# A change to a kernel

A Trainium2 kernel in Tile. Each change is traced through the code before it is run; then its result is given, and at the end why.

## The inputs

From the reference program:

~~~python
D_MODEL = 1024
BATCH = 1
SEQ = 1024
DEPTH = 2
DEC_BATCH = 8
DEC_SEQ = 8
PAST_LEN = 256
PAGE_SIZE = 128
N_A_LAYERS = DEPTH // 2
N_B_LAYERS = DEPTH - N_A_LAYERS
SSM_GROUP = 16
N_GROUPS = D_MODEL // SSM_GROUP
SSM_STATE = 64
SSM_CHUNK = 128
DT_MIN = 1e-3
DT_MAX = 1e-1
N_HEADS = 8
HEAD_DIM = 64
V_DIM = 2 * HEAD_DIM
QK_WIDTH = N_HEADS * 2 * HEAD_DIM
V_WIDTH = N_HEADS * V_DIM
D_FF = 2816
CONV_W = 3
Q_BLOCK = 128
NORM_EPS = 1e-6
kernel_name = 'yoco_s5_diffattn_convffn_step'
~~~

The reference program's inputs, by name, type and shape:

~~~text
x_prompt: float32 [1, 1024, 1024]
x_sample: float32 [8, 8, 1024]
state_ssm_re: float32 [1, 8, 64, 64]
state_ssm_im: float32 [1, 8, 64, 64]
state_conv: float32 [2, 8, 2, 5632]
cache_k: float32 [20, 128, 8, 128]
cache_v: float32 [20, 128, 8, 128]
page_table: int32 [8, 2]
a_pre_g: float32 [1, 1024]
a_post_g: float32 [1, 1024]
ssm_lam_re: float32 [1, 64, 64]
ssm_lam_im: float32 [1, 64, 64]
ssm_log_dt: float32 [1, 64]
ssm_b_re: float32 [1, 64, 64, 16]
ssm_b_im: float32 [1, 64, 64, 16]
ssm_c_re: float32 [1, 64, 16, 64]
ssm_c_im: float32 [1, 64, 16, 64]
ssm_d: float32 [1, 1024]
glu_w: float32 [1, 1024, 2048]
kv_norm_g: float32 [1024]
w_k: float32 [1024, 1024]
w_v: float32 [1024, 1024]
b_pre_g: float32 [1, 1024]
b_post_g: float32 [1, 1024]
w_q: float32 [1, 1024, 1024]
lam_q1: float32 [1, 64]
lam_k1: float32 [1, 64]
lam_q2: float32 [1, 64]
lam_k2: float32 [1, 64]
sub_g: float32 [1, 128]
w_o: float32 [1, 1024, 1024]
f_pre_g: float32 [2, 1024]
f_post_g: float32 [2, 1024]
w_up: float32 [2, 1024, 5632]
conv_w: float32 [2, 3, 5632]
conv_b: float32 [2, 5632]
w_down: float32 [2, 2816, 1024]
~~~

## The kernel

This version passes the check below. Parts that the changes do not touch are left out, as marked.

~~~python
import math
from contextlib import ExitStack
import concourse.bass as bass
import concourse.tile as tile
from concourse import mybir
from concourse.bass import ds, ts
from concourse.masks import make_identity
from concourse._compat import with_exitstack
F32 = mybir.dt.float32
BF16 = mybir.dt.bfloat16
F32R = mybir.dt.float32r
I32 = mybir.dt.int32
AF = mybir.ActivationFunctionType
ALU = mybir.AluOpType
AX = mybir.AxisListType
PSUM = bass.MemoryType.PSUM
DRAM = bass.MemoryType.DRAM
P = 128
D = 1024
KT = D // P
SEQ = 1024
NB = 8
NQ = 8
TS = NB * NQ
T = SEQ + TS
NTT = SEQ // P
G = 64
C = 16
S = 64
L = 8
NCH = SEQ // L
NU = NCH + NB
FF = 2816
F2 = 2 * FF
NF = FF // P
NH = 8
HD = 64
VD = 128
PAST = 256
EPS = 1e-6
LAM_INIT = 0.8 - 0.6 * math.exp(-0.3 * 1)
MAGIC = 12582912.0
RSQ_MAGIC = float(0x5F3759DF - (1 << 22) - (1 << 30))
TWO_PI = 6.283185
HALF_PI = 1.5707963
TG = SEQ + 10 * NB
def bc(ap, axis, n):
    a = ap.unsqueeze(axis)
    shp = list(a.shape)
    shp[axis] = n
    return a.broadcast_to(shp)
def consts():
    import numpy as np
    r = np.arange(P)
    h, j, q = r // 16, (r // 8) % 2, r % 8
    rows = np.stack([8.0 * 2.0 ** -(h + 1.0), q, j == 0, j == 1], axis=1).astype(np.float32)
    sel = ((h * NQ + q)[:, None] == np.arange(NH * NQ)[None, :]).astype(np.float32)
    return {"c_rows": rows, "c_sel": sel}
@with_exitstack
def trunk_kernel(ctx, tc, I, O):
    nc = tc.nc
    V = nc.vector
    A = nc.scalar
    PE = nc.tensor
    GP = nc.gpsimd
    uid = [0]
    def nm(s):
        uid[0] += 1
        return f"{s}_{uid[0]}"
    cpool = ctx.enter_context(tc.tile_pool(name="cpool", bufs=1))
    pspool = ctx.enter_context(tc.tile_pool(name="pspool", bufs=1, space=PSUM))
    dpool = ctx.enter_context(tc.tile_pool(name="dpool", bufs=1, space=DRAM))
    xpool = ctx.enter_context(tc.tile_pool(name="xpool", bufs=1, side="right"))
    def psum(tag="mm"):
        return pspool.tile([P, 512], F32, tag=tag, name=nm(tag), bufs=5 if tag == "mm" else 3)
    def psum_t():
        return psum("tr")
    def ctile(shape, tag, dtype=F32):
        return cpool.tile(shape, dtype, tag=tag, name=tag)
    ident = ctile([P, P], "ident")
    make_identity(nc, ident)
    halfpi = ctile([P, 1], "halfpi")
    V.memset(halfpi, HALF_PI)
    x1d = dpool.tile([T, D], F32, tag="x1d", name="x1d")
    zsd = dpool.tile([24, 96, P], F32, tag="zsd", name="zsd")
    def flat(t, n=512):
        return t[:, 0:n]
    def rstd_from(pool, ss, n, parts, tag, n_mean=D, bufs=None):
        kw = {"bufs": bufs} if bufs else {}
        v = pool.tile([P, n], F32, tag=tag + "v", name=nm("rv"), **kw)
        s = pool.tile([P, n], F32, tag=tag + "s", name=nm("rs"), **kw)
        r = pool.tile([P, n], F32, tag=tag + "r", name=nm("rr"), **kw)
        p = slice(0, parts)
        V.tensor_scalar(v[p], ss, -0.5 / n_mean, -0.5 * EPS, op0=ALU.mult, op1=ALU.add)
        V.tensor_scalar(r[p].bitcast(I32), v[p].bitcast(I32), -0.5, RSQ_MAGIC, op0=ALU.mult, op1=ALU.add)
        for _ in range(3):
            if n == 1:
                V.scalar_tensor_tensor(s[p], r[p], r[p], v[p], op0=ALU.mult, op1=ALU.mult)
            else:
                V.tensor_tensor(s[p], r[p], r[p], ALU.mult)
                V.tensor_tensor(s[p], s[p], v[p], ALU.mult)
            V.scalar_tensor_tensor(r[p], s[p], 1.5, r[p], op0=ALU.add, op1=ALU.mult)
        return r
    xh = xpool.tile([P, KT, T], F32R, tag="xT_hi", name="xT_hi")
    xl = xpool.tile([P, KT, T], F32R, tag="xT_lo", name="xT_lo")
    def split_evac(hi_ap, lo_ap, ps_ap, scale=None):
        if scale is None:
            A.copy(hi_ap, ps_ap)
            V.tensor_tensor(lo_ap, ps_ap, hi_ap.bitcast(F32), ALU.subtract)
        else:
            A.mul(hi_ap, ps_ap, scale)
            V.scalar_tensor_tensor(lo_ap, ps_ap, scale, hi_ap.bitcast(F32), op0=ALU.mult, op1=ALU.subtract)
    def pexp(pool, out, x, shape, tag):
        def pt(shp, t, dtype=F32):
            return pool.tile(shp, dtype, tag=t, name=nm(t))
        xc = pt(shape, tag + "xc")
        n = pt(shape, tag + "n")
        f = pt(shape, tag + "f")
        q = pt(shape, tag + "q")
        p2 = pt(shape, tag + "p2", I32)
        V.tensor_scalar(xc, x, -87.0, 88.0, op0=ALU.max, op1=ALU.min)
        V.tensor_scalar(n, xc, 1.4426950408889634, MAGIC, op0=ALU.mult, op1=ALU.add)
        V.tensor_scalar(n, n, MAGIC, None, op0=ALU.subtract)
        V.scalar_tensor_tensor(f, n, -0.693359375, xc, op0=ALU.mult, op1=ALU.add)
        V.scalar_tensor_tensor(f, n, 2.1219444005469058e-4, f, op0=ALU.mult, op1=ALU.add)
        V.tensor_scalar(q, f, 1.0 / 5040, None, op0=ALU.mult)
        for cf in (1.0 / 720, 1.0 / 120, 1.0 / 24, 1.0 / 6, 0.5, 1.0):
            V.scalar_tensor_tensor(q, q, cf, f, op0=ALU.add, op1=ALU.mult)
        V.tensor_scalar(p2, n, 127.0, 8388608.0, op0=ALU.add, op1=ALU.mult)
        V.scalar_tensor_tensor(out, q, 1.0, p2.bitcast(F32), op0=ALU.add, op1=ALU.mult)
    def s5(then):
        with ExitStack() as c5:
            c5l = ExitStack()
            small = c5.enter_context(tc.tile_pool(name="s5small", bufs=1, side="right"))
            keep = c5l.enter_context(tc.tile_pool(name="s5keep", bufs=1))
            def kt_(shape, tag):
                return (keep if tag in ("Dt", "Yt") else small).tile(shape, F32, tag=tag, name=tag)
            xp = I["x_prompt"][0].rearrange("(k j) d -> k j d", j=L)
            xq = I["x_sample"]
            xsd = dpool.tile([TS, D], F32, tag="xsd", name="xsd")
            def smp(w):
                gw = P // NB * C
                return xsd[:, w * gw : (w + 1) * gw].rearrange("(b j) (g c) -> g b j c", j=L, c=C)
# ... lines 144 to 150 left out
            PH = kt_([P, 4, 8], "PH")
# ... lines 152 to 158 left out
            with tc.tile_pool(name="s5prep", bufs=1, reuse_waits="tile") as pr:
                def pt(shape, tag, dtype=F32):
                    return pr.tile(shape, dtype, tag=tag, name=tag)
# ... lines 162 to 176 left out
                xj = [pr.tile([P, D], F32, tag="xj", name=nm("xj"), bufs=4) for _ in range(4)]
# ... lines 178 to 185 left out
                s1 = pt([TS, 1], "s1")
                A.activation(sq[0:TS], xs, AF.Square, accum_out=s1)
                ss = pt([P, L], "ss")
                for j in range(L):
                    if j >= 4:
                        xj.append(pr.tile([P, D], F32, tag="xj", name=nm("xj"), bufs=4))
                        nc.sync.dma_start(xj[j], xp[:, j])
                    A.activation(sq, xj[j], AF.Square, accum_out=ss[:, j : j + 1])
                for s, h_ in enumerate(("state_ssm_re", "state_ssm_im")):
                    nc.sync.dma_start(ht[:, :, s, :], I[h_][0].rearrange("(q b) g p -> (b g) q p", b=2))
                r = rstd_from(pr, s1, 1, TS, "r1")
                A.mul(xs, xs, r[0:TS])
                nc.sync.dma_start(xsd, xs)
# ... lines 199 to 211 left out
                V.tensor_scalar(th, li, dt_, None, op0=ALU.mult)
                ph = pt([G, S], "ph")
                tn = pt([G, S], "tn")
                V.tensor_scalar(tn, th, 0.15915494309189535, MAGIC, op0=ALU.mult, op1=ALU.add)
                V.tensor_scalar(tn, tn, MAGIC, None, op0=ALU.subtract)
                V.scalar_tensor_tensor(ph, tn, -6.28125, th, op0=ALU.mult, op1=ALU.add)
                V.scalar_tensor_tensor(ph, tn, -1.9353071795864769e-3, ph, op0=ALU.mult, op1=ALU.add)
                V.tensor_scalar(ph, ph, 0.15915494309189535, None, op0=ALU.mult)
                Tm = pt([G, 10, S], "Tm")
                Tn = pt([G, 10, S], "Tn")
                ph8 = pt([G, S], "ph8")
                t8 = pt([G, S], "t8")
                GP.tensor_tensor(Tm[:, 0:9], bc(ph, 1, 9), bc(mv, 2, S), ALU.mult)
                V.tensor_scalar(t8, ph, 8.0, None, op0=ALU.mult)
                V.tensor_scalar(ph8, t8, MAGIC, None, op0=ALU.add)
                V.tensor_scalar(ph8, ph8, MAGIC, None, op0=ALU.subtract)
# ... lines 228 to 243 left out
                R = pt([G, 10, S], "R")
# ... lines 245 to 281 left out
                NT = pt([G, 4, L, 2, S], "NT")
# ... lines 283 to 301 left out
                EX = pt([G, 4, 2, S], "EX")
                for h in range(2):
# ... lines 304 to 306 left out
                    GP.tensor_copy(EX[:, 3, h], ph8[q])
                r = rstd_from(pr, ss, L, P, "r")
                GP.tensor_copy(rs, r)
                btv = bt.rearrange("g s p c -> g (s p) c")
# ... lines 311 to 359 left out
            bp = c5l.enter_context(tc.tile_pool(name="s5blk", bufs=2, reuse_waits="tile"))
            up = c5l.enter_context(tc.tile_pool(name="s5unit", bufs=2, reuse_waits="tile"))
            BG = 8
            NBK = G // BG
            NE = NCH + 1
# ... lines 365 to 367 left out
            def bt_(tag, bufs=None):
                return bp.tile([P, BG, P], F32, tag=tag, name=nm(tag), **({"bufs": bufs} if bufs else {}))
            M1s = [bt_(f"M1{i}", 1) for i in range(2)]
            Rs = [up.tile([P, 3, NE], F32, tag=f"R{i}", name=f"R{i}", bufs=1) for i in range(3)]
# ... lines 372 to 403 left out
            def load(b):
                zk = bp.tile([P, L, P], F32, tag="zk", name=nm("zk"), bufs=3)
                nc.sync.dma_start(zk, xp[:, :, b * P : (b + 1) * P])
                blocks[b] = [zk]
            def scale(b):
                xg = bt_("xg")
                zk = blocks[b][0]
                blocks[b].append(xg)
                for j in range(L):
                    A.mul(v4(xg)[:, :, j], zk[:, j].rearrange("p (g c) -> p g c", c=C), rs[:, j : j + 1])
                    if j % 4 == 3:
                        yield
            def tables(b):
                gs = slice(b * BG, (b + 1) * BG)
                def tb(w):
                    return Dt[:, w, :, gs].rearrange("p j g -> p g j").unsqueeze(3).broadcast_to([P, BG, L, C])
                def yb(w):
                    return Yt[:, w, gs].unsqueeze(2).broadcast_to([P, BG, L, C])
# ... lines 422 to 437 left out
            def lags(b):
# ... lines 439 to 448 left out
                dd = bp.tile([C, BG, C], F32, tag="dd", name=nm("dd"), bufs=1)
# ... lines 450 to 454 left out
            def ut(tag, w=P, bufs=2):
                return up.tile([P, 3, w], F32, tag=tag, name=nm(tag), bufs=bufs)
# ... lines 457 to 476 left out
            def states(k):
                b, u0, nu = units[k]
                U, M2, za = live[k]
                ps, pw = psum(), psum()
                for i in range(nu):
                    PE.matmul(ps[:, i * NU : (i + 1) * NU], M2[:, i, 0:P], U[:, i], start=True, stop=True)
                for i in range(nu):
                    PE.matmul(pw[:, i * P : (i + 1) * P], M2[:, i, 64 : 64 + P], U[:, i, NB:NU], start=True, stop=True)
                live[k] = U, za, ps, pw
            def factors(k):
                g0, nu = units[k][0] * BG + units[k][1], units[k][2]
                A.copy(Rs[k % 3][:, 0:nu, 1:NCH], bc(r8[:, g0 : g0 + nu], 2, NCH - 1))
            def scan(k):
                b, u0, nu = units[k]
                U, za, ps, pw = live[k]
                R = Rs[k % 3]
# ... lines 493 to 503 left out
                E = ut("E", NE)
# ... lines 505 to 510 left out
            def out(k):
                b, u0, nu = units[k]
                zk, xg, gn, cl, cw = blocks[b]
                M1 = M1s[b % 2]
                U, cE, sE = live.pop(k)
                g0 = b * BG + u0
                ps = psum()
                for i in range(nu):
                    o = ps[:, i * P : (i + 1) * P]
                    PE.matmul(o, U[:, i, NB:NU], M1[:, u0 + i], start=True, stop=False)
                    PE.matmul(o, cE[:, i], cl[:, u0 + i], start=False, stop=False)
                    PE.matmul(o, sE[:, i], cw[:, u0 + i], start=False, stop=True)
                pq = ps[:, 3 * P : 4 * P]
                for i in range(nu):
                    PE.matmul(pq[32 * i : 32 * i + 32, 0:P], U[:, i, 0:32], M1[:, u0 + i], start=True, stop=False,
                              skip_group_check=True)
                for i in range(nu):
                    PE.matmul(pq[32 * i : 32 * i + NB, 0:P], G0[:, :, g0 + i], cl[:, u0 + i],
                              start=False, stop=True, skip_group_check=True)
                live[k] = ps
            def gelu(k):
                b, u0, nu = units[k]
                zk, ps = blocks[b][0], live.pop(k)
                A.activation(zk[:, :, u0 * C : (u0 + nu) * C].rearrange("p t (u c) -> p u t c", c=C),
                             ps[:, 0 : nu * P].rearrange("p (u t c) -> p u t c", t=L, c=C),
                             AF.Gelu_apprx_tanh)
                zs = up.tile([P, P], F32, tag="zs", name=nm("zs"))
                A.activation(zs[0 : 32 * nu], ps[0 : 32 * nu, 3 * P : 4 * P], AF.Gelu_apprx_tanh)
                nc.sync.dma_start(zsd[k, 0 : 32 * nu], zs[0 : 32 * nu])
            def z_out(b):
                zk = blocks.pop(b)[0]
                pz = [psum_t(), psum()]
                for jh in range(2):
# ... lines 544 to 557 left out
                def run(*gs):
                    for g in gs:
                        next(g, None)
# ... lines 561 to 644 left out
    wstack = ExitStack()
    pools = {}
    ORDER = [NTT] + list(range(NTT))
    ORDER_U = [0, 3, 1, 4, 2, 5, 6, NTT, 7]
    ORDER_O = [NTT, 0, 3, 1, 4, 2, 5, 6, 7]
    def open_w():
        pools["w"] = wstack.enter_context(tc.tile_pool(name="wpool", bufs=1, reuse_waits="tile"))
    def open_dense():
        if "w" not in pools:
            open_w()
        pools["ph"] = wstack.enter_context(tc.tile_pool(name="phase", bufs=1, reuse_waits="tile"))
    def close_dense():
        wstack.close()
        pools.clear()
    NWX = 11
    def wslot(name, dtype=F32):
        c = pools["wc"] = (pools.get("wc", -1) + 1) % NWX
        return pools["w"].tile([P, 1024], dtype, tag=f"wx{c}", name=nm(name), bufs=1)
    def load_w(parts, gains=None):
        wp = pools["w"]
        raw = wp.tile([P, 1024], F32, tag="raw", name=nm("raw"), bufs=2)
        hi, lo = wslot("whi", F32R), wslot("wlo", F32R)
        for view, src in parts:
            nc.sync.dma_start(view(raw), src)
        if gains is not None:
            n = gains.shape[1]
            rv = raw.rearrange("p (n w) -> p n w", n=n)
            GP.tensor_tensor(rv, rv, bc(gains, 2, 1024 // n), ALU.mult)
        A.copy(hi, raw)
        V.tensor_tensor(lo, raw, hi.bitcast(F32), ALU.subtract)
        return hi, lo
    NACC, NGR = 14, 5
    def slot(tag, shape=None, dtype=F32):
        al = {"gx": "acc", "post": "acc", "junk": "gr"}
        shp, bufs = {"acc": ([P, 2 + SEQ + NB * 10], NACC), "gx": ([P, 4, 2 * P], NACC), "gr": ([P, 512], NGR),
                     "xr": ([P, D], 2), "junk": ([P, D], NGR), "post": ([P, D], NACC),
                     "cvo": ([P, 4, 18], 2), "cpar": ([P, 2 * NF, 20], 1), "ss": ([P, 1], 4)}[tag]
        tag = al.get(tag, tag)
        return pools["ph"].tile(shape or shp, dtype, tag=tag, name=nm(tag), bufs=bufs)
    def mm3(out, lh, ll, rh, rl, start, stop, skip=False):
        kw = {"skip_group_check": True} if skip else {}
        PE.matmul(out, lh, rh, start=start, stop=False, **kw)
        PE.matmul(out, lh, rl, start=False, stop=False, **kw)
        PE.matmul(out, ll, rh, start=False, stop=stop, **kw)
    def tokens(tt):
        return (tt * P, P) if tt < NTT else (SEQ, TS)
    def row_bcast(src):
        t = slot("post")
        nc.sync.dma_start(t, src.partition_broadcast(P))
        return t
    def square_sum(y, n):
        junk = slot("junk", dtype=BF16)
        ss = slot("ss")
        A.activation(junk[0:n], y, AF.Square, accum_out=ss[0:n])
        return ss[0:n]
    def rms_rstd(t, n):
        return rstd_from(pools["ph"], square_sum(t, n), 1, n, "n1", bufs=4)
    def tail_a(y, tt, post, xsrc, xdst, last=False):
        t0, n = tokens(tt)
        xr = slot("xr")
        nc.sync.dma_start(xr[0:n], xsrc(tt))
        halves = (slice(512, D), slice(0, 512)) if last else (slice(0, D),)
        ss = square_sum(y, n)
        for hs in halves:
            V.tensor_tensor(y[:, hs], y[:, hs], post[0:n, hs], ALU.mult)
        r = rstd_from(pools["ph"], ss, 1, n, "n1", bufs=4)
        for hs in halves:
            V.scalar_tensor_tensor(y[:, hs], y[:, hs], r[0:n], xr[0:n, hs], op0=ALU.mult, op1=ALU.add)
            nc.sync.dma_start(xdst(tt)[:, hs], y[:, hs])
    def tail_n(y, tt, gain=None):
        n = tokens(tt)[1]
        r = rms_rstd(y, n)
        if gain is None:
            A.mul(y, y, r[0:n])
        else:
            V.scalar_tensor_tensor(y, y, r[0:n], gain[0:n], op0=ALU.mult, op1=ALU.mult)
    def transposed(y, n):
        ps = psum_t()
        m = y.shape[1] // P
        for c in range(m):
            PE.transpose(ps[:, c * n : (c + 1) * n], y[:, c * P : (c + 1) * P], ident[0:n, 0:n])
        return ps[:, 0 : m * n].rearrange("p (c t) -> p c t", c=m)
    def tail_b(y, tt, scale=None):
        t0, n = tokens(tt)
        for h in range(2):
            split_evac(xh[:, 4 * h : 4 * h + 4, t0 : t0 + n], xl[:, 4 * h : 4 * h + 4, t0 : t0 + n],
                       transposed(y[:, 512 * h : 512 * h + 512], n), scale)
    HT = 384
    class Combos:
        def __init__(self):
            self.tiles = [slot("acc", [P, 3, HT], F32R) for _ in range(8)]
        def view(self, s, part, kt, n=1):
            t, a = divmod(4 * s + kt, 3)
            return self.tiles[4 * part + t][:, a : a + n]
        def rhs(self, s, kt):
            return [self.view(s, part, kt)[:, 0] for part in range(2)]
        def store(self, s, t, c0):
            k = 0
            while k < 4:
                n = min(3 - (4 * s + k) % 3, 4 - k)
                hi, lo = [self.view(s, part, k, n)[:, :, c0 : c0 + P] for part in range(2)]
                split_evac(hi, lo, t[:, k : k + n])
                k += n
        def pair(self, ya, yb, tt):
            t0 = tt * P
# ... lines 750 to 760 left out
    class Tail:
        def __init__(self):
            self.n, self.q, self.combos, self.gain, self.lag = [], [], None, None, 2
        def add(self, y, tt, *a):
            tail_a(y, tt, *a)
            self.norm()
            self.n.append((y, tt))
            if len(self.q) > self.lag:
                self.pop()
        def norm(self):
            for a in self.n:
                tail_n(*a, self.gain)
            self.q += self.n
            self.n = []
        def pop(self):
            if self.q:
                y, tt = self.q.pop(0)
                if self.combos and HT <= tt * P < 2 * HT:
                    self.combos.pair(self.first, y, tt)
                else:
                    tail_b(y, tt)
                    self.first = y
    tail = Tail()
    def x_in(tt):
        t0, n = tokens(tt)
        return I["x_prompt"][0, t0 : t0 + n] if tt < NTT else I["x_sample"].rearrange("b q d -> (b q) d")
    def x_out(tt):
        t0, n = tokens(tt)
        return O["y_prompt"][0, t0 : t0 + n] if tt < NTT else O["y_sample"].rearrange("b q d -> (b q) d")
    def x_scr(buf):
        def f(tt):
            t0, n = tokens(tt)
            return buf[t0 : t0 + n]
        return f
    def sample_pair(t=None):
        t = slot("gx", [P, KT, 2 * TS], F32R) if t is None else t
        A.copy(t[:, :, 0:TS], xh[:, :, SEQ:T].bitcast(F32))
        V.tensor_copy(t[:, :, TS : 2 * TS], xl[:, :, SEQ:T].bitcast(F32))
        return t
    def tok_mm(tt, units, xsx):
        t0, n = tokens(tt)
        ps = psum()
        for kt in range(KT):
            wh, wl = (u[:, kt % 2] for u in units[kt // 2])
            if n == P:
                mm3(ps, xh[:, kt, t0 : t0 + n], xl[:, kt, t0 : t0 + n], wh, wl, kt == 0, kt == KT - 1)
            else:
                PE.matmul(ps, xsx[:, kt], wh, start=kt == 0, stop=False)
                PE.matmul(ps, xsx[:, kt], wl, start=False, stop=kt == KT - 1)
        return ps
    def half_units(wsrc, half, gains=lambda k2: None):
        wv = wsrc.rearrange("(kt p) f -> p kt f", p=P)
        u3 = lambda t: t.rearrange("p (k f) -> p k f", f=512)
        hs = slice(half * 512, half * 512 + 512)
        units = []
        for k2 in range(KT // 2):
            hi, lo = load_w([(u3, wv[:, 2 * k2 : 2 * k2 + 2, hs])], gains(k2))
            units.append((u3(hi), u3(lo)))
        return units
    def fold_sample(dst, ps, t=None):
        t = slot("gr") if t is None else t
        A.copy(t[0:TS], ps[TS : 2 * TS])
        V.tensor_tensor(dst, ps[0:TS], t[0:TS], ALU.add)
    def glu_units(q):
        wv = I["glu_w"][0].rearrange("(kt p) f -> p kt f", p=P)
        u4 = lambda t: t.rearrange("p (k s f) -> p k s f", k=2, s=2)
        u3 = lambda t: t.rearrange("p (k f) -> p k f", k=2)
        us = []
        for k2 in range(KT // 2):
            hi, lo = load_w([(lambda r, s=s: u4(r)[:, :, s],
                              wv[:, 2 * k2 : 2 * k2 + 2, s * D + q * 256 : s * D + (q + 1) * 256])
                             for s in range(2)])
            us.append((u3(hi), u3(lo)))
        return us
    def glu(ws):
        zt = slot("acc")[0:TS, 0:D]
        zv = zt.rearrange("r (b g c) -> r b g c", g=8, c=16)
        for u in range(3):
            for j in range(min(3, 8 - 3 * u)):
                zs = zsd.rearrange("(b u) r w -> u r b w", u=3)[u, 32 * j : 32 * j + NB]
                nc.sync.dma_start(zv[:, :, 3 * u + j], zs.rearrange("s b (t c) -> (s t) b c", c=16))
        post = row_bcast(I["a_post_g"][0])
        tail.gain = row_bcast(I["f_pre_g"][0])
        ao = {}
        for q in range(4):
            if q:
                ws = glu_units(q)
            qs_ = slice(q * 256, (q + 1) * 256)
            for tt in ORDER_U:
                n = tokens(tt)[1]
                if q == 0:
                    ao[tt] = slot("acc")
                    if tt == ORDER_U[4]:
                        tail_b(zt, NTT)
                        xsx = sample_pair()
                ps = tok_mm(tt, ws, None if n == P else xsx)
                if n < P:
                    g = slot("gr")[0:n]
                    fold_sample(g, ps)
                else:
                    g = ps
                sg = slot("gr")
                A.activation(sg[0:n, 0:256], g[:, 256:512], AF.Sigmoid)
                V.tensor_tensor(ao[tt][0:n, qs_], g[:, 0:256], sg[0:n, 0:256], ALU.mult)
                if q == 3:
                    if tt == 0:
                        tail.combos = Combos()
                    y = ao[tt][0:n, 0:D]
                    tail.add(y, tt, post, x_in, x_scr(x1d))
            if q == 0:
                conv_params(0)
                lam_column(cpool)
        tail.norm()
    NPAR = 20
    NCV = 18
    LORD = (NTT, 0, 2, 4, 6)
    def conv_params(i):
        cpar = slot("cpar")
        pools["cpar"] = cpar
        for q in range(6):
            fq = min(8, 2 * NF - 8 * q)
            fs = slice(q * 8 * P, (q * 8 + fq) * P)
            rows = slot("xr")
            nc.sync.dma_start(rows[0:3, 0 : fq * P], I["conv_w"][i, :, fs])
            nc.sync.dma_start(rows[3:4, 0 : fq * P], I["conv_b"][i : i + 1, fs])
            nc.sync.dma_start(rows[4:NPAR, 0 : fq * P],
                                I["state_conv"][i].rearrange("b r f -> (b r) f")[:, fs])
            ps = psum_t()
            for f in range(fq):
                PE.transpose(ps[:, f * NPAR : (f + 1) * NPAR], rows[0:NPAR, f * P : (f + 1) * P],
                             ident[0:NPAR, 0:NPAR])
            V.tensor_copy(cpar[:, q * 8 : q * 8 + fq], ps[:, 0 : fq * NPAR].rearrange("p (f r) -> p f r", r=NPAR))
    def ffn_up(i, down):
        cp = pools["cpar"]
        tail.gain = None
        wv = I["w_up"][i].rearrange("(kt p) f -> p kt f", p=P)
        u3 = lambda t: t.rearrange("p (k f) -> p k f", f=P)
        st, cvos = {}, {}
        cb = tail.combos
        def inputs(f):
            raws, hbs = [], []
            for s in range(2):
                raw = pools["w"].tile([P, 1024], F32, tag="raw", name=nm("raw"), bufs=2)
# ... lines 904 to 918 left out
            for s in range(2):
                hb = slot("acc")
                hs = hb[:, 2 + SEQ :].rearrange("p (b r) -> p b r", r=10)
                GP.memset(hb[:, 0:2], 0.0)
                GP.tensor_copy(hs[:, :, 0:2], cp[:, s * NF + f, 4:NPAR].rearrange("p (b r) -> p b r", r=2))
                hbs.append(hb)
            st[f] = ws, hbs, []
        def prod(ps, w, k0, rhs, start):
            for k in range(4):
                rh, rl = rhs(k)
                mm3(ps[:, 0:HT], w[0][:, k0 + k], w[1][:, k0 + k], rh, rl, start and k == 0, k == 3, True)
        def x(k0, t0):
            return lambda k: (xh[:, k0 + k, t0 : t0 + HT], xl[:, k0 + k, t0 : t0 + HT])
        NAHEAD = 1
        def first(f):
# ... lines 934 to 940 left out
            if f < NAHEAD:
                prod(p1, wg, 4, x(4, 0), False)
                A.copy(hg[:, lo], v1)
                yield
            prod(p2, w12, 4, lambda k: cb.rhs(0, k), True)
            V.tensor_tensor(u2, v2, m1, ALU.add)
            prod(p3, w12, 0, x(0, HT), True)
            prod(p2, w34, 0, lambda k: cb.rhs(1, k), False)
            V.tensor_tensor(u3_, v2, m1, ALU.add)
            V.tensor_tensor(u3_, v3, u3_, ALU.add)
            if f >= NAHEAD:
                prod(p1, wg, 4, x(4, 0), False)
                A.copy(hg[:, lo], v1)
            prod(p3, w34, 4, x(4, HT), False)
            V.tensor_tensor(u2, v3, u2, ALU.add)
            yield
            prod(p2, wv_, 4, lambda k: cb.rhs(2, k), False)
            V.tensor_tensor(m1, v2, m1, ALU.add)
            yield
        def rest(f, s):
            ws, hbs, _ = st[f]
            hi, lo = ws[3 * s]
            hb = hbs[s]
            n0, wd = 2 * HT, T - 2 * HT
            hs = hb[:, 2 + SEQ :].rearrange("p (b r) -> p b r", r=10)
            ps = psum()
            for kt in range(KT):
                mm3(ps[:, 0:wd], hi[:, kt], lo[:, kt], xh[:, kt, n0:T], xl[:, kt, n0:T], kt == 0, kt == KT - 1)
            wp = SEQ - n0
            A.copy(hb[:, 2 + n0 : 2 + SEQ], ps[:, 0:wp])
            A.copy(hs[:, :, 2:10], ps[:, wp:wd].rearrange("p (b q) -> p b q", q=NQ))
        def conv(f, s):
            _, hbs, hcs = st[f]
# ... lines 974 to 977 left out
            hb = hbs[s]
            hs = hb[:, 2 + SEQ :].rearrange("p (b r) -> p b r", r=10)
            hc = slot("acc")[:, 0:TG]
            A.activation(hc, hb[:, 2 : 2 + TG], AF.Identity, bias=cp[:, ft, 3:4], scale=cp[:, ft, 2:3])
# ... lines 982 to 985 left out
            GP.tensor_copy(co[:, 0:2], hb[:, SEQ : SEQ + 2])
            GP.tensor_copy(co[:, 2:NCV].rearrange("p (b r) -> p b r", r=2), hs[:, :, 8:10])
            if s == 0:
                A.activation(hc, hc, AF.Gelu_apprx_tanh)
            hcs.append(hc)
        def outputs(f):
            hcs = st.pop(f)[2]
            V.tensor_tensor(hcs[1], hcs[0], hcs[1], ALU.mult)
            nc.sync.dma_start(gd[f, :, 0:TG], hcs[1])
            if f % 2 == 1:
                cvo = cvos.pop(f - 1)
                ps = psum_t()
                for j in range(4):
# ... lines 999 to 1008 left out
        for _ in range(3):
            next(g)
            tail.pop()
        while tail.q:
            tail.pop()
        for s in range(2):
            rest(0, s)
# ... lines 1016 to 1026 left out
    class Down:
        WOP = ("b11", "t1", "t2", "b21", "b22", "t3", "t4")
        AOP = {"b11": 0, "b21": 1, "t4": 2, "t1": 3, "t2": 4, "t3": 5, "b22": 6}
# ... lines 1030 to 1044 left out
        def weights(self, c):
# ... lines 1046 to 1053 left out
            for e in range(2):
                raw = [pools["w"].tile([P, 1024], F32, tag="raw", name=nm("raw"), bufs=2) for _ in range(2)]
# ... lines 1056 to 1075 left out
        def load(self, c, n=99):
            if c < len(self.plan):
                if c not in self.loads:
                    self.loads[c] = self.weights(c)
                for _ in range(n):
                    if next(self.loads[c], 0) == 0:
                        break
        def piece(self):
            self.np = (self.np + 1) % 10
            return self.pc[self.np] if self.np < 7 else slot("acc", dtype=F32R)[:, 0:896]
        def upto(self, k):
            while self.staged <= min(k, len(self.steps) - 1):
                self.stage(self.staged)
                self.staged += 1
        def stage(self, k):
            c, tt = self.steps[k]
            kind, f0, nf = self.plan[c]
            t0, n = tokens(tt)
            if kind == "p" or tt == NTT:
                w = n if tt < NTT else 10 * NB
# ... lines 1096 to 1133 left out
        def begin(self):
            self.load(0)
            self.upto(1)
    def ffn_down(dn, i, xsrc, xdst, norm):
        acc = {}
        post = [None]
        nch = len(dn.plan)
        def done(tt):
            n = tokens(tt)[1]
            y = acc[tt][0:n, 0:D]
            if n < P:
                u = slot("xr")
                A.copy(u[0:n], acc[tt][n : 2 * n, 0:D])
                V.tensor_tensor(y, y, u[0:n], ALU.add)
            if norm:
                tail.add(y, tt, post[0], xsrc, xdst)
            else:
                tail_a(y, tt, post[0], xsrc, xdst, tt == NTT - 1)
        def plain(k, c, tt):
            kind, f0, nf = dn.plan[c]
            n = tokens(tt)[1]
            if c == 0:
                acc[tt] = slot("acc")
            gx, ws = dn.gx.pop(k), dn.ws[c]
            pa = [psum(), psum()]
            for f in range(nf):
# ... lines 1160 to 1175 left out
        def add(tt, h, ps):
            a = acc[tt][:, h * 512 : (h + 1) * 512]
            V.tensor_tensor(a, ps, a, ALU.add)
        def sample(k, c):
            gx, ws = dn.gx.pop(k), dn.ws[c]
            def prod(ps, o, w, start):
                for e in range(2):
                    for j in range(2):
                        PE.matmul(ps, gx[:, 2 * e + o, 0 : 2 * TS], ws[e, w][j], start=start and e + j == 0,
                                  stop=e + j == 2, skip_group_check=True)
# ... lines 1186 to 1188 left out
            prod(p2, 0, "t1", True)
            prod(p2, 1, "b22", False)
            add(NTT, 1, p2)
            prod(p1, 1, "b21", False)
            add(NTT, 0, p1)
        def pair(k, c, ta):
            gx, ws = dn.gx.pop(k), dn.ws[c]
            def prod(ps, w, start):
                for e in range(2):
                    (ah, al), (wh, wl) = gx[e], ws[e, w]
                    o = dn.AOP[w]
                    mm3(ps, ah[:, o], al[:, o], wh, wl, start and e == 0, e == 1, True)
# ... lines 1201 to 1207 left out
            yield
            prod(p1, "t2", False)
            add(ta, 1, p1)
            yield
# ... lines 1212 to 1214 left out
            yield
            prod(p2, "b22", False)
            add(ta, 1, p2)
            yield
# ... lines 1219 to 1225 left out
        def flush():
            while rest:
                g, cn = rest.pop()
                next(g)
                dn.load(cn, 1)
        def finish():
            while ends:
                done(ends.pop(0))
        for k, (c, tt) in enumerate(dn.steps):
# ... lines 1235 to 1270 left out
    def lam_column(lp):
# ... lines 1272 to 1275 left out
        pr_ = lp.tile([P, 2], F32, tag="lpr", name="lpr")
# ... lines 1277 to 1283 left out
        e = lp.tile([P, 2], F32, tag="le", name="le")
# ... lines 1285 to 1290 left out
    NK = PAST + NQ
    class Samples:
        def __init__(self, pool):
            self.pool = pool
            t = self.t = lambda shape, tag, bufs=1: pool.tile(shape, F32, tag=tag, name=nm(tag), bufs=bufs)
# ... lines 1296 to 1311 left out
            self.pgt = pool.tile([1, NB * 2], I32, tag="pgt", name="pgt", bufs=1)
# ... lines 1313 to 1329 left out
        def new_keys(self):
            ks = slot("acc")[0:TS, 0:D]
            nc.sync.dma_start(ks, kd[SEQ:T])
            self.ksT = slot("cpar", [P, NH, TS])
            ps = psum_t()
            for h in range(NH):
                PE.transpose(ps[:, h * TS : (h + 1) * TS], ks[:, h * P : (h + 1) * P], ident[0:TS, 0:TS])
            V.tensor_copy(self.ksT, ps.rearrange("p (h t) -> p h t", t=TS))
        def page(self, cache, b, n):
            t = slot("acc")
            pg = nc.sync.value_load(self.pgt[0:1, 2 * b + n : 2 * b + n + 1], min_val=0,
                                    max_val=I["cache_k"].shape[0] - 1)
            nc.sync.dma_start(t[:, 0:D], I[cache][ds(pg, 1)].rearrange("o p h e -> (o p) (h e)"))
            return t
# ... lines 1344 to 1357 left out
        def scores(self, b):
            kT = self.kT.pop(b)
            ps = psum()
            for hp in range(2):
# ... lines 1362 to 1367 left out
            V.tensor_scalar(mx, mx, -1.0, None, op0=ALU.mult)
            A.activation(st, st, AF.Exp, bias=mx, accum_out=sl)
            V.reciprocal(sl, sl)
            V.tensor_tensor(sl, sl, self.rc, ALU.mult)
# ... lines 1372 to 1374 left out
        def weights(self, b):
            st, cb = self.st.pop(b)
            ps = psum_t()
            for n in range(3):
                w = min(P, NK - n * P)
                PE.matmul(ps[0:w, n * TS : (n + 1) * TS], st[:, n * P : n * P + w], cb, start=True, stop=True)
            if b % 4 == 0:
                self.wt = slot("xr", [P, 4, 3, TS])
            wt = self.wt[:, b % 4]
            A.copy(wt[:, 0:2], ps[:, 0 : 2 * TS].rearrange("p (n t) -> p n t", t=TS))
            A.copy(wt[0:NQ, 2], ps[0:NQ, 2 * TS : 3 * TS])
            self.w[b] = wt
        def values(self, b):
            wt = self.w.pop(b)
            vp = [self.page("cache_v", b, n) for n in range(2)] + [slot("acc")]
            nc.sync.dma_start(vp[2][0:NQ, 0:D], vd[SEQ + b * NQ : SEQ + (b + 1) * NQ])
# ... lines 1391 to 1399 left out
            ob, sq = self.obs[b % 4], self.sq
            ss = self.t([P, 2], "oss", 2)
            pv = ps[:, 0 : 2 * VD].rearrange("p (g e) -> p g e", e=VD)
            A.copy(ob, pv)
            for g in range(2):
                A.activation(sq, ob[:, g], AF.Square, accum_out=ss[:, g : g + 1])
            r = rstd_from(self.pool, ss, 2, P, "nos", n_mean=VD, bufs=2)
            V.tensor_tensor(ob, ob, bc(r, 2, VD), ALU.mult)
            dst = od[SEQ + b * NQ : SEQ + (b + 1) * NQ].rearrange("q (g c e) -> q g c e", g=2, c=4)
            for c in range(4):
                nc.sync.dma_start(dst[:, :, c], ob[40 * c : 40 * c + NQ])
    def kv_proj(sa):
# ... lines 1412 to 1421 left out
        def q_steps():
            for half in range(2):
                ps = psum()
                for k2 in range(KT // 2):
                    raw = pools["w"].tile([P, 1024], F32, tag="raw", name=nm("raw"), bufs=2)
# ... lines 1427 to 1430 left out
                    for i in range(2):
                        kt = 2 * k2 + i
                        PE.matmul(ps, xsq[:, kt], u3(hi)[:, i], start=kt == 0, stop=False, skip_group_check=True)
                        PE.matmul(ps, xsq[:, kt], u3(lo)[:, i], start=False, stop=kt == KT - 1, skip_group_check=True)
                fold_sample(qtok[half], ps)
            sa.queries(qtok)
        qs = q_steps()
        for wname, oname, scr in (("w_k", "k", kd), ("w_v", "v", vd)):
            op = O[oname + "_prompt"][0].rearrange("t h e -> t (h e)")
            os_ = O[oname + "_sample"].rearrange("b q h e -> (b q) (h e)")
            for half in range(2):
                ws = half_units(I[wname], half, kvg)
                hs = slice(half * 512, half * 512 + 512)
                for tt in ORDER:
                    t0, n = tokens(tt)
                    ps = tok_mm(tt, ws, xsx)
                    o = slot("gr")
                    if n == P:
                        A.copy(o, ps)
                    else:
                        fold_sample(o[0:n], ps)
                    nc.sync.dma_start(scr[t0 : t0 + n, hs], o[0:n])
                    nc.sync.dma_start(op[t0 : t0 + n, hs] if tt < NTT else os_[:, hs], o[0:n])
                    tail.pop()
                    if oname == "k" and (9 * half + ORDER.index(tt)) % 2 == 1:
                        next(qs, None)
# ... lines 1457 to 1474 left out
    def attention():
        with ExitStack() as ca:
            ap1 = ca.enter_context(tc.tile_pool(name="att1", bufs=1, reuse_waits="tile"))
            ap = ca.enter_context(tc.tile_pool(name="att", bufs=1, reuse_waits="tile"))
            def at(shape, tag, bufs=1, dtype=F32, pool=None):
                return (pool or ap).tile(shape, dtype, tag=tag, name=nm(tag), bufs=bufs)
            wq = I["w_q"][0].rearrange("(kt p) f -> p kt f", p=P)
            heads = {}
            QY = (1, 3, 5)
            def bias(h):
                tb = at([P, SEQ], "tb", 2, pool=ap1)
                if h == 0:
                    GP.iota(tb, pattern=[[4, SEQ]], base=-4 * (SEQ - P), channel_multiplier=-4,
                            allow_small_or_imprecise_dtypes=True)
                    GP.affine_select(tb[:, SEQ - P :], tb[:, SEQ - P :], pattern=[[-1, P]], compare_op=ALU.is_ge,
                                     fill=-1e32, base=0, channel_multiplier=1)
                else:
                    GP.tensor_scalar(tb, heads[h - 1]["tb"], 0.5, None, op0=ALU.mult)
                return tb
            def values_in(h):
                v = heads[h]["v"] = at([P, NTT, VD], f"v{h % 2}")
                (nc.sync if h else GP).dma_start(v, vd[0:SEQ, h * P : (h + 1) * P].rearrange("(n p) e -> p n e", p=P))
            def prep(h):
                hc = slice(h * P, (h + 1) * P)
                H = heads[h] = {}
# ... lines 1500 to 1543 left out
            def row_in(tt):
                t0, n = tokens(tt)
                e = D if tt == NTT else D - 2 * P
                rows[tt] = at([P, D], ("kr", "row")[tt % 2])
                nc.sync.dma_start(rows[tt][0:n, 0:e], od[t0 : t0 + n, 0:e])
            def row_T(tt):
                t = rows.pop(tt)
                if tt < NTT:
                    for h in (NH - 2, NH - 1):
                        A.copy(t[:, h * P : (h + 1) * P], heads[h]["oh"][:, tt])
                tail_b(t[0 : tokens(tt)[1]], tt, sgc)
            us = []
            def o_weights(k2):
                wv = I["w_o"][0].rearrange("(kt p) f -> p kt f", p=P)
                tags = (("qwh", "qwl"), ("kh00", "kh10"), ("kl00", "kl10"), ("qx00", "qx10"))[k2]
                raw = at([P, 2, 512], "qraw")
                hi, lo = [at([P, 2, 512], t, 1, F32R) for t in tags]
                nc.sync.dma_start(raw, wv[:, 2 * k2 : 2 * k2 + 2, 0:512])
                A.copy(hi, raw)
                (GP if k2 < OWG else V).tensor_tensor(lo, raw, hi.bitcast(F32), ALU.subtract)
                us.append((hi, lo))
            def o_half(tt, us, xsx):
                t0, n = tokens(tt)
                ps = tok_mm(tt, us, xsx)
                o = at([P, 512], "oo", 2)
                if n == P:
                    A.copy(o, ps)
                else:
                    fold_sample(o[0:n], ps, at([P, 512], "oo", 2))
                (GP if tt in OL else nc.scalar).dma_start(yod[t0 : t0 + n], o[0:n])
            def stage_a(h, i):
                H = heads[h]
# ... lines 1576 to 1578 left out
                S_ = [at([P, SEQ], f"S{j}", 4) for j in range(2)]
                for j in range(2):
                    for c in range(nch):
# ... lines 1582 to 1584 left out
                        qt = H["qx"][j][:, i * P : (i + 1) * P]
                        PE.matmul(ps[:, 0:w], qt, H["kh"][j][:, k0 : k0 + w], start=True, stop=False)
                        PE.matmul(ps[:, 0:w], qt, H["kl"][j][:, k0 : k0 + w], start=False, stop=True)
                        b0 = (NTT - 1 - i) * P + k0
                        V.tensor_tensor_reduce(S_[j][:, k0 : k0 + w], ps[:, 0:w], H["tb"][:, b0 : b0 + w],
                                               0.125, -3e38, ALU.add, ALU.max, mx[:, j, c : c + 1])
                V.tensor_reduce(sm, mx[:, :, 0:nch], AX.X, ALU.max, negate=True)
                for j in range(2):
                    A.activation(S_[j][:, 0:nk], S_[j][:, 0:nk], AF.Exp, bias=sm[:, j : j + 1],
                                 accum_out=sl[:, j : j + 1])
                return S_, sl
            def stage_b(h, i, S_, sl, mid=None):
                H = heads[h]
# ... lines 1598 to 1604 left out
                for kb0 in range(0, i + 1, 4):
# ... lines 1606 to 1610 left out
                    A.copy(wt[:, 0:nb], ps[:, 0 : nb * P].rearrange("p (b q) -> p b q", q=P))
                    if mid is not None and kb0 == 0:
                        mid()
                    for b in range(nb):
# ... lines 1615 to 1618 left out
                oj = at([P, VD], "oj", 2, BF16)
                A.activation(oj, oh, AF.Square, accum_out=H["ss"][:, i : i + 1])
                if h == NH - 1:
                    r = rstd_from(ap, H["ss"][:, i : i + 1], 1, P, "n1", n_mean=VD, bufs=2)
                    V.tensor_scalar(oh, oh, r, None, op0=ALU.mult)
                elif i == QORD[-1]:
                    r = rstd_from(ap, H["ss"], NTT, P, "no", n_mean=VD)
                    V.tensor_tensor(H["oh"], H["oh"], bc(r, 2, VD), ALU.mult)
                    if h < NH - 2:
# ... lines 1628 to 1631 left out
            LA = 3
            OL = (0,)
            OWG = 4
            OWN = (-3, -2, -1, 0)
            STEPS = [0, 1, 1, 2, 2, 3, 3, 4, 4, 4]
            steps = {}
            QORD = [0, 1, 2, 3, 4, 5, 6, 7]
            items = [(h, QORD[i] if h < NH - 1 else NTT - 1 - i) for h in range(NH) for i in range(NTT)]
            live = {}
            for n in range(-LA, len(items)):
# ... lines 1642 to 1656 left out
                if n % NTT == 0:
                    heads[h]["ss"] = at([P, NTT], "sso", 2)
                    heads[h]["oh"] = at([P, NTT, VD], "oh", 2)
                if n == (NH - 1) * NTT:
                    row_in(NTT)
                    row_in(NTT - 1)
                if h < NH - 1:
                    stage_b(h, i, *live.pop(n))
                elif i == NTT - 1:
                    row_T(NTT)
                    row_in(i - 1)
                    stage_b(h, i, *live.pop(n))
                else:
                    def mid():
                        if i == NTT - 2:
                            o_half(NTT, us, sample_pair(at([P, KT, 2 * TS], "v0", 1, F32R)))
                        else:
                            o_half(i + 2, us, None)
                    stage_b(h, i, *live.pop(n), mid)
                    row_T(i + 1)
                    if i:
                        row_in(i - 1)
            o_half(1, us, None)
            row_T(0)
            o_half(0, us, None)
    def o_proj():
        ws = half_units(I["w_o"][0], 1)
        post = row_bcast(I["b_post_g"][0])
        tail.gain, tail.lag = row_bcast(I["f_pre_g"][1]), 1
        conv_params(1)
        xsx = sample_pair()
        for tt in ORDER_O:
            if tt == 0:
                tail.combos = Combos()
            t0, n = tokens(tt)
            y = slot("acc")
            nc.sync.dma_start(y[0:n, 0:512], yod[t0 : t0 + n])
            ps = tok_mm(tt, ws, xsx)
            if n == P:
                A.copy(y[:, 512:D], ps)
            else:
                fold_sample(y[0:n, 512:D], ps)
            tail.add(y[0:n, 0:D], tt, post, x_scr(x2d), x_scr(x3d))
        tail.norm()
    dtile = lambda name, shape: dpool.tile(shape, F32, tag=name, name=name)
    x2d = dtile("x2d", [T, D])
    gd = dtile("gd", [NF, P, TG])
    x3d = dtile("x3d", [T, D])
    kd = dtile("kd", [T, D])
    vd = dtile("vd", [T, D])
    od = dtile("od", [T, D])
    yod = dtile("yod", [T, 512])
    kvgc = ctile([P, KT], "kvg")
    bpgc = ctile([P, KT], "bpg")
    nlam = ctile([P, 1], "nlam")
    sgc = ctile([P, 1], "sgc")
    first = {}
    def glu_first():
        open_w()
        first["ws"] = glu_units(0)
    s5(glu_first)
    open_dense()
    glu(first["ws"])
    down = Down(0)
    ffn_up(0, down)
    ffn_down(down, 0, x_scr(x1d), x_scr(x2d), True)
    with tc.tile_pool(name="satt", bufs=1, reuse_waits="tile") as sp:
        kv_proj(Samples(sp))
    close_dense()
    attention()
    open_dense()
    o_proj()
    down = Down(1)
    ffn_up(1, down)
    ffn_down(down, 1, x_scr(x3d), x_out, False)
    close_dense()
_INS = ["x_prompt", "x_sample", "state_ssm_re", "state_ssm_im", "state_conv", "cache_k", "cache_v", "page_table",
# ... lines 1734 to 1736 left out
_OUTS = [("y_prompt", (1, SEQ, D)), ("y_sample", (NB, NQ, D)), ("ssm_re_prompt", (1, 1, G, S)),
# ... lines 1738 to 1740 left out
def kernel(**inputs):
    import numpy as np
    import concourse.bacc as bacc
    from concourse.bass_utils import run_bass_kernel_spmd
    nc = bacc.Bacc("TRN2", target_bir_lowering=False, num_devices=1)
    arrays, I, O = {}, {}, {}
    for name, a in [(n, inputs[n]) for n in _INS] + list(consts().items()):
        a = np.ascontiguousarray(a)
        arrays[f"in_{name}_dram"] = a
        I[name] = nc.dram_tensor(f"in_{name}_dram", a.shape, mybir.dt.from_np(a.dtype), kind="ExternalInput").ap()
    for name, shape in _OUTS:
        O[name] = nc.dram_tensor(f"out_{name}_dram", shape, F32, kind="ExternalOutput").ap()
# ... lines 1753 to 1757 left out
~~~

## The check

Each version is built for the chip and then run in the instruction-level simulator with its race detector on. The run must end, and the outputs must be finite and agree with the reference within bounds. A version can fail by a data race, a semaphore race, a deadlock, NaN or inf, wrong values, a read of memory that it has not written, or a refusal by the build. The simulator fills memory that was never written with NaN and refuses most reads of bytes that still belong to an earlier tile. Tile gives a tile its slot at its first write; tiles of one tag take their slots in the order in which the code first writes them, while other ready work may be reordered; a deadlock over slots is found when the kernel is built. The race detector takes semaphore waits and drains, with what follows from them, as order. Queue order serves between TensorE's matmuls and transposes, except in the row-tile case below; on another engine it does not order a compute instruction's write after an earlier compute instruction's read, whatever the distance. It also counts as data races, when nothing orders them, two engines on one PSUM bank and 32-partition quadrant, reads included; two matmuls from different row tiles of one tiling mode into one bank and quadrant; and two Pool instructions in which different Q7 cores both read or both write the same 16 partitions, the cores being counted from each operand's start partition. A wait on an engine's compute instruction covers its earlier compute instructions. Most reads of SBUF or PSUM bytes last written under another tensor's name are refused, padding included.

## Change 1, to the kernel above

~~~diff
--- before.py
+++ after.py
@@ -85,15 +85,22 @@
     zsd = dpool.tile([24, 96, P], F32, tag="zsd", name="zsd")
     def flat(t, n=512):
         return t[:, 0:n]
-    def rstd_from(pool, ss, n, parts, tag, n_mean=D, bufs=None):
+    def rstd_from(pool, ss, n, parts, tag, n_mean=D, bufs=None, pre=None, aside=False):
         kw = {"bufs": bufs} if bufs else {}
         v = pool.tile([P, n], F32, tag=tag + "v", name=nm("rv"), **kw)
         s = pool.tile([P, n], F32, tag=tag + "s", name=nm("rs"), **kw)
         r = pool.tile([P, n], F32, tag=tag + "r", name=nm("rr"), **kw)
         p = slice(0, parts)
-        V.tensor_scalar(v[p], ss, -0.5 / n_mean, -0.5 * EPS, op0=ALU.mult, op1=ALU.add)
+        if pre is None:
+            V.tensor_scalar(v[p], ss, -0.5 / n_mean, -0.5 * EPS, op0=ALU.mult, op1=ALU.add)
+        else:
+            V.scalar_tensor_tensor(v[p], ss, -0.5 / n_mean, pre, op0=ALU.mult, op1=ALU.add)
         V.tensor_scalar(r[p].bitcast(I32), v[p].bitcast(I32), -0.5, RSQ_MAGIC, op0=ALU.mult, op1=ALU.add)
         for _ in range(3):
+            if aside:
+                GP.tensor_scalar(s[p], r[p], r[p], v[p], op0=ALU.mult, op1=ALU.mult)
+                GP.tensor_scalar(r[p], s[p], 1.5, r[p], op0=ALU.add, op1=ALU.mult)
+                continue
             if n == 1:
                 V.scalar_tensor_tensor(s[p], r[p], r[p], v[p], op0=ALU.mult, op1=ALU.mult)
             else:
@@ -695,25 +702,42 @@
     def square_sum(y, n):
         junk = slot("junk", dtype=BF16)
         ss = slot("ss")
-        A.activation(junk[0:n], y, AF.Square, accum_out=ss[0:n])
+        A.activation(junk[0:n, 0 : y.shape[1]], y, AF.Square, accum_out=ss[0:n])
         return ss[0:n]
-    def rms_rstd(t, n):
-        return rstd_from(pools["ph"], square_sum(t, n), 1, n, "n1", bufs=4)
+    def aside(tt):
+        return tt < 6
+    sums = {}
+    def part(y, tt, post, c0, c1):
+        n = tokens(tt)[1]
+        ss = square_sum(y[:, c0:c1], n)
+        if c0:
+            p = sums[tt][0]
+            GP.tensor_scalar(ss, ss, -0.5 / D, None, op0=ALU.mult)
+            GP.tensor_tensor(p, ss, p, ALU.add)
+        else:
+            p = pools["ph"].tile([P, 1], F32, tag=f"pre{tt}", name=nm("pre"), bufs=1)[0:n]
+            GP.tensor_scalar(p, ss, -0.5 / D, -0.5 * EPS, op0=ALU.mult, op1=ALU.add)
+        V.tensor_tensor(y[:, c0:c1], y[:, c0:c1], post[0:n, c0:c1], ALU.mult)
+        sums[tt] = p, c1
     def tail_a(y, tt, post, xsrc, xdst, last=False):
         t0, n = tokens(tt)
         xr = slot("xr")
         nc.sync.dma_start(xr[0:n], xsrc(tt))
         halves = (slice(512, D), slice(0, 512)) if last else (slice(0, D),)
-        ss = square_sum(y, n)
-        for hs in halves:
-            V.tensor_tensor(y[:, hs], y[:, hs], post[0:n, hs], ALU.mult)
-        r = rstd_from(pools["ph"], ss, 1, n, "n1", bufs=4)
+        pre, c = sums.pop(tt, (None, 0))
+        ss = square_sum(y[:, c:], n)
+        if c:
+            V.tensor_tensor(y[:, c:], y[:, c:], post[0:n, c:], ALU.mult)
+        else:
+            for hs in halves:
+                V.tensor_tensor(y[:, hs], y[:, hs], post[0:n, hs], ALU.mult)
+        r = rstd_from(pools["ph"], ss, 1, n, "n1", bufs=4, pre=pre, aside=aside(tt))
         for hs in halves:
             V.scalar_tensor_tensor(y[:, hs], y[:, hs], r[0:n], xr[0:n, hs], op0=ALU.mult, op1=ALU.add)
             nc.sync.dma_start(xdst(tt)[:, hs], y[:, hs])
     def tail_n(y, tt, gain=None):
         n = tokens(tt)[1]
-        r = rms_rstd(y, n)
+        r = rstd_from(pools["ph"], square_sum(y, n), 1, n, "n1", bufs=4, aside=aside(tt))
         if gain is None:
             A.mul(y, y, r[0:n])
         else:
@@ -862,7 +886,9 @@
                 sg = slot("gr")
                 A.activation(sg[0:n, 0:256], g[:, 256:512], AF.Sigmoid)
                 V.tensor_tensor(ao[tt][0:n, qs_], g[:, 0:256], sg[0:n, 0:256], ALU.mult)
-                if q == 3:
+                if q < 3:
+                    part(ao[tt][0:n, 0:D], tt, post, 256 * q, 256 * q + 256)
+                else:
                     if tt == 0:
                         tail.combos = Combos()
                     y = ao[tt][0:n, 0:D]
@@ -1691,6 +1717,7 @@
             t0, n = tokens(tt)
             y = slot("acc")
             nc.sync.dma_start(y[0:n, 0:512], yod[t0 : t0 + n])
+            part(y[0:n, 0:D], tt, post, 0, 512)
             ps = tok_mm(tt, ws, xsx)
             if n == P:
                 A.copy(y[:, 512:D], ps)
~~~

### Trace

1. The hunks, in order.
 - `rstd_from` gains `pre` and `aside`. `pre` replaces the first Vector op. `aside` moves the three Newton rounds to GpSimd, on the same tags `n1v`, `n1s`, `n1r`.
 - `square_sum` narrows its junk output to the input's width. `rms_rstd` goes. New are `aside(tt)`, the dict `sums`, and `part`, with tags `pre0`..`pre8` of [P, 1] in the `phase` pool.
 - `tail_a` pops `sums`, squares only `y[:, c:]` and multiplies only that part by `post`. `tail_n` calls `rstd_from` directly.
 - `glu` calls `part` for q = 0, 1, 2 on 256 columns each. `o_proj` calls `part` on columns 0:512 after the `yod` load.
 - No PSUM tile is added.

2. Arithmetic of `pre` in `glu`, tt = 0, n = 128.
 - q = 0: `p = ss0 * (-0.5/D) - 0.5*EPS`, with `c0 = 0`, and `sums[0] = p, 256`.
 - q = 1: `ss` is scaled by -0.5/D and added to `p`; `sums[0] = p, 512`. q = 2 leaves 768.
 - q = 3: `pre, c = sums.pop(tt, (None, 0))` gives c = 768, and `V.scalar_tensor_tensor(v[p], ss, -0.5 / n_mean, pre, ...)` gives `ss3 * (-0.5/D) + p`.
 - EPS enters once, and the four quarters are 0:256, 256:512, 512:768 and 768:1024. The sum equals the old `v` up to rounding.

3. Is any column squared after `post` has already been applied, or multiplied twice? In `part`, `square_sum` is traced before the `V.tensor_tensor` on the same columns, and Tile tracks the write after the Scalar read. In `tail_a` only `y[:, 768:]` is squared and multiplied. When c is 0 the old `halves` loop runs. Each column gets `post` once.

4. `o_proj`: the DMA writes `y[0:n, 0:512]`, then `part(y[0:n, 0:D], tt, post, 0, 512)` reads exactly those columns. Columns 512:D come afterwards from `A.copy` or `fold_sample`, before `tail.add`. There c = 512, so `pre` covers the first half and `ss` the second. The sample item tt = 8 has n = 64: `p` is `[0:n]`, `v[p]` has 64 partitions, `post[0:n, ...]` matches. No unwritten element is read.

5. Do stale `sums` entries leak from `glu` into `ffn_down`? All nine items of `ORDER_U` reach `tail.add` at q = 3, each popping its entry. `ORDER_O` likewise pops all nine. In `ffn_down` the pop yields `(None, 0)`, hence `y[:, 0:]` and the old first line. With `last` true both halves are multiplied as before.

6. The Newton rounds on GpSimd. `GP.tensor_scalar(s[p], r[p], r[p], v[p], mult, mult)` gives r·r·v. `GP.tensor_scalar(r[p], s[p], 1.5, r[p], add, mult)` gives (s + 1.5)·r. With v = -x/2 that is the old step. `aside` is passed only with n = 1, so each scalar operand is [n, 1]; the [P, 8], [P, 2] and `NTT` callers keep the default. All operands are fp32 in SBUF, so GpSimd's lack of PSUM access is not touched. An immediate beside a pointer scalar: the Trainium skill (DVE scalar operands) speaks of an immediate beside the other scalar for Vector; for GpSimd it does not say, but nothing printed forbids it.

7. Pool ordering. The Trainium skill (GPSIMD) warns that consecutive Pool instructions are no barrier between cores. Here every operand starts at partition 0, so core k stays on its own 16 partitions, and the shared-partition race does not arise. Within a round the second op reads `s`, which the first wrote, and the next round reads `r`; these read-after-write edges also carry the write of `s` after its earlier read. Tile places the waits. The final `r` goes to Vector or to `A.mul`, again tracked. The seed of `r` is written through `bitcast(I32)` on the same tile, so name and bytes agree.

8. `GP.tensor_scalar(ss, ss, ...)` follows Scalar's `accum_out=ss[0:n]`, and `GP.tensor_tensor(p, ss, p, ALU.add)` reads `ss` and the older `p`. The first `p` write is at `c0 = 0`, before any `p` read. No other engine writes `p`; Vector reads it once at the end.

9. Can slots lock up?
 - `junk` shares the five `gr` slots. Per glu unit the first-write order is optional `g` and fold tile, then `sg`, then `junk`. `sg` and `g` are last read by the `ao` product, which precedes `part`; `junk` has no reader. In the sample unit the fold tile is held while `g` is first written, and `g` while `sg` is, but of these tiles no more than two are needed at once, and there are five `gr` slots.
 - `ss` has four slots. Each is released after two GpSimd reads or one Vector read, none needing a later `ss`.
 - `n1v`, `n1s`, `n1r` have four each; `tail_a` takes one and ends with the scalar_tensor_tensor, `tail_n` likewise. `n1s` now has its first write on GpSimd for tt < 6 and on Vector otherwise, but code order is still met.
 - `preN` has one buffer and one tile per pool opening: once in `glu`, once in `o_proj` after `close_dense` and a new `open_dense`.

10. Does `acc` order change? In `glu`: `zt`, `post`, gain, `ao` for 0, 3, 1, 4, then `xsx`, then the other five: 13 of 14. `part` takes no `acc` slot, and `post` was already held to q = 3. In `o_proj` the first write of `y` is still the `yod` DMA. Could GpSimd's `GP.memset(hb[:, 0:2], 0.0)` in `inputs`, which needs an `acc` slot, sit before a Newton round that frees it? `tail.norm()` ends both `glu` and `o_proj`, so those rounds come earlier in code; later `tail.pop()` calls issue no GpSimd op. No cycle closes.

11. PSUM and Vector rules. The new Vector ops read `y` and `post`, or `ss` and `pre`, in SBUF, all at partition 0, so the two-quadrant hang does not apply. The junk output is `[0:n, 0:256]`, matching the input's 256; 512 and 1024 fit in [P, D] BF16, which is 2048 bytes, one `gr` slot.

12. Space. Nine new [P, 1] tags, at 32 bytes after padding, add 288 bytes to `phase`. Printed parts:
 - `xh` and `xl` 69632;
 - `wx` and `raw` 13 × 4096 = 53248;
 - `acc` 14 × 4424 = 61936;
 - `gr` 10240, `xr` 8192, `cpar` 3520, `cvo` 576;
 - `ss` 128 and `n1*` 384.
 These come to 207856 of about 212992. The constants and the `satt` pool, open beside `phase`, are partly left out in `Samples.__init__`, `kv_proj` and `lam_column`, so the total cannot be formed. A refusal for space is a possibility, not a finding.

13. Names. `rms_rstd` is removed; its one printed caller, `tail_n`, was rewritten. `part` in `Combos` is a comprehension variable or a parameter, hence local. The keyword `aside=aside(tt)` calls the outer function, and inside `rstd_from` the parameter shadows it harmlessly.

14. Weighing. No fault is established. The riskiest new access is Vector's read of `pre` after three GpSimd updates; `p = sums[tt][0]` with `GP.tensor_tensor(p, ss, p, ALU.add)` keeps it one tracked tile. The remaining doubts are the 288 bytes in a tight pool, then GpSimd's mixed scalar form. The forecast is a pass.

Verdict before the run: it passes the check (chance of passing: 82 in 100).

### Result

The version passed the check.

## Why change 1 passed

A near version deadlocked:

~~~text
DeadlockException: Deadlock detected!
Tile pre_517_2917 (needed by I-2919, InstTensorTensor from kernel.py::716) is waiting for a slot of tag 'pre0' of pool 'phase' (bufs=1); all of that tag's slots are held by pre_424_2439.
Tile xr_662_3709 (needed by I-3710, InstDMACopy from kernel.py::724) is waiting for a slot of tag 'xr' of pool 'phase' (bufs=2); all of that tag's slots are held by xr_641_3600, xr_649_3647.
Tile pre_522_2952 (needed by I-2954, InstTensorTensor from kernel.py::716) is waiting for a slot of tag 'pre3' of pool 'phase' (bufs=1); all of that tag's slots are held by pre_430_2474.
[cut]
~~~

From that version to this one:

~~~diff
--- before.py
+++ after.py
@@ -711,9 +711,10 @@
         n = tokens(tt)[1]
         ss = square_sum(y[:, c0:c1], n)
-        p = pools["ph"].tile([P, 1], F32, tag=f"pre{tt}", name=nm("pre"), bufs=1)[0:n]
         if c0:
+            p = sums[tt][0]
             GP.tensor_scalar(ss, ss, -0.5 / D, None, op0=ALU.mult)
-            GP.tensor_tensor(p, ss, sums[tt][0], ALU.add)
+            GP.tensor_tensor(p, ss, p, ALU.add)
         else:
+            p = pools["ph"].tile([P, 1], F32, tag=f"pre{tt}", name=nm("pre"), bufs=1)[0:n]
             GP.tensor_scalar(p, ss, -0.5 / D, -0.5 * EPS, op0=ALU.mult, op1=ALU.add)
         V.tensor_tensor(y[:, c0:c1], y[:, c0:c1], post[0:n, c0:c1], ALU.mult)
~~~

The riskiest place is the slot of `pre{tt}`, a tag with `bufs=1`. In `glu` the helper `part` runs three times per item, at q = 0, 1 and 2, and the value must live until `tail_a` pops it at q = 3. In this version only the `else` branch, `c0 == 0`, calls `pools["ph"].tile(... tag=f"pre{tt}" ...)`; later calls take `p = sums[tt][0]` and update it in place with `GP.tensor_tensor(p, ss, p, ALU.add)`. One tile per item needs one slot.

The near version made a new tile on every call and ran `GP.tensor_tensor(p, ss, sums[tt][0], ALU.add)`. The add writes the new tile while reading the old one. The new tile needs the single slot at that write, and the old tile cannot release it until the same instruction has read it: a cycle of one instruction. The message says this: `pre_517_2917`, needed by an InstTensorTensor, waits on tag `pre0`, held by `pre_424_2439`; `pre3` likewise. The `xr` line is likely a consequence, as the tails behind it never finish.

That a slot is given at first write comes from the check's text; that the older tile keeps it until its last access is read from the message, which names that tile as the holder. The deadlock is found at build, so no program reaches a chip.

The trace in hindsight. The forecast was right. Step 9 decides it, saying `preN` has "one buffer and one tile per pool opening", though it does not spell out that a second tile would block itself; step 14 names the in-place add. One unsupported step: step 10 says "later `tail.pop()` calls issue no GpSimd op"; `pair`'s body, which `pop` can call, is left out, so that is unsupported rather than shown wrong. Its count of 13 `acc` slots (zt, two rows, nine `ao`, `xsx`) recounts correctly; `Combos` takes 8 more at q = 3, uncounted. Step 12's 207856 adds up, but its `acc` line is false: `Combos` takes [P, 3, 384] tiles of 4 bytes under the same tag, 4608 bytes, and a tag's slots are sized to its largest tile, so `acc` is 14 × 4608 = 64512 and the printed parts come to 210432, nearer the limit than the trace said. Step 9 is loose in two places, neither of which changes its conclusion: at `c0 = 0` an `ss` is released after one GpSimd read, and `tail_n` without a gain ends with `A.mul`. The result settles the doubts on space and on GpSimd's mixed scalar form for build and simulator; on the chip, not run.

To carry over. When a running value is kept in a tag with one buffer, check that each update writes the same tile in place: a new tile whose first write reads the old one waits for a slot that the same instruction must free.
